# A change to a kernel

A Trainium2 kernel in raw Bass. Each change is traced through the code before it is run; then its result is given, and at the end why.

## The inputs

From the reference program:

~~~python
D_MODEL = 1024
BATCH = 1
SEQ = 256
DEPTH = 2
GRID_W = 64
HEAD_DIM = 64
EPS = 1e-6
ROPE_THETA = 10000.0
Q_BLOCK = 128
NEG_INF = -1e30
NA_HEADS = 4
NA_WIN_ROWS = 8
NA_WIN_COLS = 16
GQA_Q_HEADS = 6
GQA_KV_HEADS = 2
DIL_GROUPS = ((128, 1), (512, 4), (2048, 16))
DIL_HEADS_PER_GROUP = 2
DIL_HEADS = len(DIL_GROUPS) * DIL_HEADS_PER_GROUP
QA_W = NA_HEADS * HEAD_DIM
QB_W = GQA_Q_HEADS * HEAD_DIM
QC_W = DIL_HEADS * HEAD_DIM
KA_W = NA_HEADS * HEAD_DIM
KB_W = GQA_KV_HEADS * HEAD_DIM
KC_W = DIL_HEADS * HEAD_DIM
Q_W = QA_W + QB_W + QC_W
KV_W = KA_W + KB_W + KC_W
N_BRANCHES = 3
GATE_W = N_BRANCHES * D_MODEL
IN_W = Q_W + 2 * KV_W + GATE_W
BR_A = NA_HEADS * HEAD_DIM
BR_B = GQA_Q_HEADS * HEAD_DIM
BR_C = DIL_HEADS_PER_GROUP * HEAD_DIM
BRANCH_W = BR_A + BR_B + BR_C
FFN_DIM = 2816
N_EXPERTS = 8
TOP_K = 2
EXPERT_DIM = 3584
kernel_name = 'hybrid_gated_mixer_encoder'
_drawn_inputs = setup_inputs
def setup_inputs(seed: int = 0) -> dict:
    key = jax.random.key(seed)
    ks = jax.random.split(key, 12)
    n_dense = (DEPTH + 1) // 2
    n_moe = DEPTH // 2
    f32 = jnp.float32
    nrm = jax.random.normal
    x = nrm(ks[0], (BATCH, SEQ, D_MODEL), f32)
    norm_gains = 1.0 + 0.1 * nrm(ks[1], (DEPTH, 2, D_MODEL), f32)
    w_in = nrm(ks[2], (DEPTH, D_MODEL, IN_W), f32) * D_MODEL ** -0.5
    qk_gains = 1.0 + 0.1 * nrm(ks[3], (DEPTH, 3, 2, HEAD_DIM), f32)
    na_rpb = 0.1 * nrm(ks[4], (DEPTH, NA_HEADS, 2 * NA_WIN_ROWS - 1, 2 * NA_WIN_COLS - 1), f32)
    branch_scale = jnp.concatenate([
        jnp.full((BR_A,), BR_A ** -0.5, f32),
        jnp.full((BR_B,), BR_B ** -0.5, f32),
        jnp.full((BR_C,), BR_C ** -0.5, f32)])
    w_branch = nrm(ks[5], (DEPTH, BRANCH_W, D_MODEL), f32) * branch_scale[None, :, None]
    w_out = nrm(ks[6], (DEPTH, D_MODEL, D_MODEL), f32) * D_MODEL ** -0.5
    ffn_w_gu = nrm(ks[7], (n_dense, D_MODEL, 2 * FFN_DIM), f32) * D_MODEL ** -0.5
    ffn_w_down = nrm(ks[8], (n_dense, FFN_DIM, D_MODEL), f32) * FFN_DIM ** -0.5
    moe_router = nrm(ks[9], (n_moe, D_MODEL, N_EXPERTS), f32) * D_MODEL ** -0.5
    moe_w_gu = nrm(ks[10], (n_moe, N_EXPERTS, D_MODEL, 2 * EXPERT_DIM), f32) * D_MODEL ** -0.5
    moe_w_down = nrm(ks[11], (n_moe, N_EXPERTS, EXPERT_DIM, D_MODEL), f32) * EXPERT_DIM ** -0.5
    return {'x': x, 'norm_gains': norm_gains, 'w_in': w_in, 'qk_gains': qk_gains,
            'na_rpb': na_rpb, 'w_branch': w_branch, 'w_out': w_out,
            'ffn_w_gu': ffn_w_gu, 'ffn_w_down': ffn_w_down, 'moe_router': moe_router,
            'moe_w_gu': moe_w_gu, 'moe_w_down': moe_w_down}
def setup_inputs(seed=0):
    import zlib
    import numpy as np
    out = dict(_drawn_inputs(seed))
    spreads = {}
    factors = {}
    for name, (base, spread) in spreads.items():
        noise = np.random.default_rng([zlib.crc32(name.encode()), seed]).standard_normal(out[name].shape)
        drawn = base * np.exp(spread * noise) if base else spread * noise
        out[name] = __import__('jax').numpy.asarray(drawn.astype(out[name].dtype))
    for name, factor in factors.items():
        out[name] = (out[name] * factor).astype(out[name].dtype)
    return out
~~~

## The kernel

This version passes the check below. Parts that the changes do not touch are left out, as marked.

~~~python
from contextlib import ExitStack
import numpy as np
import concourse.bass as bass
from concourse import mybir
F32 = mybir.dt.float32
F32R = mybir.dt.float32r
I32 = mybir.dt.int32
ALU = mybir.AluOpType
ACT = mybir.ActivationFunctionType
AX_X = mybir.AxisListType.X
P = 128
SEQ, D_MODEL, DEPTH = 256, 1024, 2
BLOCKS = SEQ // P
DC = D_MODEL // P
# ... lines 15 to 17 left out
EPS = 1e-6
# ... lines 19 to 37 left out
EXPERTS, EXPERT_DIM = 8, 3584
SLOTS = 128
ROUNDS = -(-SEQ // SLOTS)
TILE = 2048
COLS = 512
# ... lines 43 to 56 left out
SCATTER_BANKS = (2, 3, 6, 7)
C_IDENT = 0
C_TRI = C_IDENT + P
# ... lines 60 to 62 left out
C_BAND = C_IOTA8 + EXPERTS
C_MOD4 = C_BAND + BLOCKS * SEQ
C_MOD16 = C_MOD4 + 4
C_COLM = C_MOD16 + 16
C_ROPE = C_COLM + GRID_W
C_END = C_ROPE + 2 * 2 * BLOCKS * HEAD
def softmax_units():
    v0 = 0
# ... lines 71 to 93 left out
    for layer in range(DEPTH):
        tiles += [("qkv", layer, n) for n in range(QKV_TILES)]
        tiles += [("gate", layer, n) for n in range(GATE_TILES)]
# ... lines 97 to 121 left out
def build(nc, x_in, norm_gains, w_in, qk_gains, na_rpb, w_branch, w_out, ffn_w_gu, ffn_w_down,
# ... lines 123 to 127 left out
    with ExitStack() as ctx:
        def sb(name, cols, dt=F32, scope=ctx):
            return scope.enter_context(nc.sbuf_tensor(name, [P, cols], dt))
# ... lines 131 to 134 left out
        def sem(name):
            return ctx.enter_context(nc.semaphore(name))
        bank = [ctx.enter_context(nc.psum_tensor(f"bank{i}", [P, 512], F32)) for i in range(8)]
        w_hi = sb("w_hi", HI_RING * TILE, F32R)
        slots = [sb_split(f"w_slot{i}", TILE) for i in range(DENSE_RING)]
        a_hi, a_lo = sb("a_hi", DC * SEQ, F32R), sb("a_lo", DC * SEQ, F32R)
# ... lines 141 to 151 stand in the diff
        head_ss = sb("head_ss", BLOCKS * QK_HEADS)
        head_rstd = sb("head_rstd", BLOCKS * QK_HEADS)
# ... lines 154 to 163 stand in the diff
            bias_sb = sb("bias_sb", BLOCKS * NA_HEADS * SEQ, F32, early)
            score_area = sb("score_area", BLOCKS * 3 * SEQ, F32, early)
            prob_area = sb("prob_area", BLOCKS * 3 * SEQ, F32, early)
# ... lines 167 to 173 stand in the diff
        v_sb = v_area[:, :].rearrange("p (b n) -> p b n", b=BLOCKS)
# ... lines 175 to 181 left out
        hT = [pair(a_hi, a_lo, DC * SEQ, SEQ), pair(b_hi, b_lo, DC * SEQ, SEQ)]
# ... lines 183 to 195 left out
        probT = probT_area[:, :].rearrange("p (c t) -> p c t", t=SEQ)
# ... lines 197 to 203 stand in the diff
        esum = exp_sum[:, :].rearrange("p (u b) -> p u b", b=BLOCKS)
        rsum = exp_rsum[:, :].rearrange("p (u b) -> p u b", b=BLOCKS)
        ident = cst[:, C_IDENT:C_IDENT + P]
        tri = cst[:, C_TRI:C_TRI + P]
# ... lines 208 to 236 stand in the diff
        lo_ready = sem("lo_ready")
        w_used = sem("w_used")
        gainT_done, gainT_ready = sem("gainT_done"), sem("gainT_ready")
        sumsq_done, rstd_ready = sem("sumsq_done"), sem("rstd_ready")
        h_ready, xT_done = sem("h_ready"), sem("xT_done")
        hT_hi_ready, hT_ready = sem("hT_hi_ready"), sem("hT_ready")
# ... lines 243 to 250 left out
        probT_done, probT_ready = sem("probT_done"), sem("probT_ready")
        pv_done, rsum_ready, o_ready = sem("pv_done"), sem("rsum_ready"), sem("o_ready")
        oT_done, oT_hi_ready, oT_ready = sem("oT_done"), sem("oT_hi_ready"), sem("oT_ready")
        sigmoid_done, y_done, y_read, merged_ready = sem("sigmoid_done"), sem("y_done"), sem("y_read"), sem("merged_ready")
        residual_done, x_ready = sem("residual_done"), sem("x_ready")
# ... lines 256 to 269 stand in the diff
        x_final, stored = sem("x_final"), sem("stored")
        block = ctx.enter_context(nc.Block())
        OVER = ROUNDS > 1
        def used(layer, kind, i):
# ... lines 274 to 279 stand in the diff
            act.wait_ge(*landed)
            if free is not None:
                act.wait_ge(w_used, free)
            nc.scalar.copy(hi_slot[n % HI_RING][:, 0:WIDTH[n]], raw[:, 0:WIDTH[n]]).then_inc(hi_ready, 1)
# ... lines 284 to 287 left out
        class Splitter:
            def __init__(self, eng, part):
                self.eng, self.part, self.next, self.next_moe = eng, part, 0, 0
            def dense(self, upto):
                for n in range(self.next, min(upto, ND)):
                    slot = n % DENSE_RING
                    if self.part == "hi":
                        split_hi(self.eng, n, (slot_landed[slot], 16 * (n // DENSE_RING + 1)), raw_slot[slot],
                                 n - HI_RING + 1 if n >= HI_RING else None)
                    else:
                        split_lo(self.eng, n, slot, n + 1)
                    self.next = n + 1
            def moe(self, item, upto):
                for j in range(self.next_moe, min(upto, MOE_TILES)):
                    n, slot = ND + j, moe_slot(j)
                    if self.part == "hi":
                        count = item * (16 * MOE_TILES // MOE_RING) + 16 * (dense_loads[slot] + j // MOE_RING + 1)
                        split_hi(self.eng, n, (slot_landed[slot], count), raw_slot[slot],
                                 item * MOE_TILES + (n - HI_RING + 1))
                    else:
                        split_lo(self.eng, n, slot, item * MOE_TILES + (n + 1))
                    self.next_moe = j + 1
                if upto >= MOE_TILES:
                    self.next_moe = 0
# ... lines 312 to 327 left out
        def _(sp):
            def source(kind, layer, n):
                def rows(w):
                    return w.rearrange("(c p) n -> p c n", p=P)
                if kind == "qkv":
                    col = n // 2 * COLS
# ... lines 334 to 338 left out
                if kind == "out":
                    return rows(w_out[layer])[:, 2 * n:2 * n + 2, :]
                if kind == "d":
# ... lines 342 to 348 stand in the diff
                    sp.wait_ge(w_used, n - DENSE_RING + 1)
                sp.dma_start(dst.rearrange("p (c n) -> p c n", c=src.shape[1]), src)\
                    .then_inc(slot_landed[n % DENSE_RING], 16)
            def load_tile(j, e):
                kind, f, half = MOE[j]
# ... lines 354 to 356 left out
                else:
                    col = f * COLS + (EXPERT_DIM if kind == "u" else 0)
# ... lines 359 to 394 left out
        def _(pool):
            steps = [0]
            def own(ins):
                steps[0] += 1
                ins.then_inc(pool_step, 1)
                pool.wait_ge(pool_step, steps[0])
            own(nc.gpsimd.memset(neg_half[:, :], -0.5))
            def load_bias(layer):
                table = na_rpb[layer, 0:1, 0, 0:1]
                for b in range(BLOCKS):
                    for half in range(P // GRID_W):
                        r = b * (P // GRID_W) + half
                        for head in range(NA_HEADS):
                            offset = (layer * NA_HEADS + head) * RPB_ROWS * RPB_COLS \
                                + (NA_WIN_ROWS - GRID_ROWS + r) * RPB_COLS + NA_WIN_COLS - GRID_W
                            src = bass.AP(table.tensor, offset,
                                          [[1, GRID_W], [RPB_COLS, GRID_ROWS], [1, GRID_W]])
                            dst = bias[half * GRID_W:(half + 1) * GRID_W, b, head, :]
# ... lines 413 to 421 stand in the diff
                own(nc.gpsimd.tensor_scalar(v, v, 1.0 / HEAD, EPS, ALU.mult, ALU.add))
                half = neg_half[:, 0:BLOCKS * (hi - lo)].rearrange("p (b h) -> p b h", b=BLOCKS)
                nc.gpsimd.tensor_tensor(hr[:, :, lo:hi], v, half, ALU.pow).then_inc(head_rstd_ready, 1)
# ... lines 425 to 431 stand in the diff
                for br in range(2):
                    groups = 2 if br == 0 else 1
                    w = HEAD // groups // 2
                    for qk in range(2):
# ... lines 436 to 439 left out
                        for half in range(2):
                            for gr in range(groups):
                                a = gr * 2 * w + half * w
                                c = gr * 2 * w + (1 - half) * w
                                last = nc.gpsimd.tensor_tensor(
# ... lines 445 to 447 left out
            def bias_mask(layer):
                pool.wait_ge(bias_loaded, 16 * BLOCKS * 2 * NA_HEADS * (layer + 1))
# ... lines 450 to 459 stand in the diff
                bias_mask(layer)
                if layer + 1 < DEPTH:
# ... lines 462 to 465 left out
            pool.wait_ge(xT_done, 4 * 2 * DEPTH)
            for b in range(BLOCKS):
# ... lines 468 to 488 stand in the diff
                for c in range(DC):
                    if c < 4:
                        act.wait_ge(xT_done, 4 * k + c + 1)
                    else:
                        act.wait_ge(hT_ready, DC * k + c - 3)
# ... lines 494 to 500 left out
                    last_tile = used(layer, "qkv", 2 * n + 1)
# ... lines 502 to 522 left out
                last_tile = used(layer, "gate", p)
# ... lines 524 to 552 left out
            for layer in range(DEPTH):
# ... lines 554 to 588 left out
                if layer % 2 == 0:
                    for s in range(FFN_STEPS):
                        gate_tile = used(layer // 2, "g", s)
                        split.dense(gate_tile + 2)
# ... lines 593 to 599 stand in the diff
            act.wait_ge(gap_ready, 1)
# ... lines 601 to 609 left out
            def expert(item, e, more):
# ... lines 611 to 626 left out
                split.moe(item, MOE_TILES)
# ... lines 628 to 635 stand in the diff
            passes(act, first_picks, expert)
        @block.vector
        def _(dve):
            steps = [0]
            def own(ins):
                steps[0] += 1
# ... lines 642 to 649 stand in the diff
                    nc.vector.tensor_copy(gainT[:, :], bank[0][:, 0:2 * DEPTH * DC]).then_inc(gainT_ready, 1)
                    dve.wait_ge(gainT_ready, 1)
                for c in range(DC):
                    dve.wait_ge(hT_hi_ready, DC * k + c + 1)
                    last = nc.vector.scalar_tensor_tensor(
# ... lines 655 to 664 left out
            def rotate(src, dst, kind, groups, b):
# ... lines 666 to 670 left out
                for gr in range(groups):
                    for half in range(2):
                        a = gr * 2 * w + half * w
                        c = gr * 2 * w + (1 - half) * w
                        last = nc.vector.tensor_tensor(
# ... lines 676 to 678 left out
                if kind == 0:
                    for kv in range(GQA_KV):
                        last = nc.vector.tensor_tensor(dst[:, kv:GQA_Q:GQA_KV, :], ra[:, kv * GQA_REP:(kv + 1) * GQA_REP, :],
# ... lines 682 to 688 stand in the diff
                    dve.wait_ge(tab_ready, layer + 1)
# ... lines 690 to 695 stand in the diff
                    nc.vector.tensor_tensor(v[:, 0:na, :], v[:, 0:na, :],
                                            qkg[:, 0, qk, :].unsqueeze(1).broadcast_to([P, na, HEAD]), ALU.mult)
                    own(rotate(v[:, na:na + nb, :], v[:, na:na + nb, :], qk, 2, b))
                    rotate(v[:, na + nb:, :], v[:, na + nb:, :], 2 + qk, 1, b).then_inc(qk_ready, 1)
                    dve.wait_ge(qk_ready, 4 * layer + 2 * qk + b + 1)
            def masked_scores(layer, u):
                tiles, _, _, kind = UNITS[u]
                n = len(tiles) * SEQ
                if kind != "B":
                    if NU * layer + u:
                        dve.wait_ge(exp_done, NU * layer + u)
                    for g in range(len(tiles)):
# ... lines 708 to 711 left out
                        if kind == "C" and DIL_GROUPS[g][1] > 1:
                            dil = DIL_GROUPS[g][1]
                            m = (mod4 if dil == 4 else mod16).unsqueeze(1).broadcast_to([P, SEQ // dil, dil])
                            for b in range(BLOCKS):
                                last = nc.vector.scalar_tensor_tensor(
# ... lines 717 to 744 left out
            def merge(layer, m):
# ... lines 746 to 757 left out
                nc.vector.tensor_tensor(gate_yc[s], c[:, 0:SEQ], gatesT[:, 2 * DC + m, :], ALU.mult).then_inc(y_read, 1)
                dve.wait_ge(y_read, k + 1)
                own(nc.vector.tensor_tensor(gate_yab[s], gate_y[s][:, 0, :], gate_y[s][:, 1, :], ALU.add))
                own(nc.vector.tensor_tensor(gate_sum[s], gate_yab[s], gate_yc[s], ALU.add))
# ... lines 762 to 767 stand in the diff
                        dve.wait_ge(residual_done, 3 * k + i + 1)
# ... lines 769 to 772 left out
            split = Splitter(dve, "lo")
            for layer in range(DEPTH):
                first = PLACE[("qkv", layer, 0)]
                split.dense(first + 2)
                norm_apply(2 * layer)
                for i in range(8):
# ... lines 779 to 787 stand in the diff
                    nc.vector.tensor_copy(qkT[:, 2 * g:2 * g + 2, :].rearrange("p c t -> p (c t)"),
# ... lines 789 to 806 left out
                if layer % 2 == 0:
# ... lines 808 to 816 stand in the diff
                        own(nc.vector.tensor_copy(hi, ffn_act[s % 2]))
                        nc.vector.tensor_tensor(lo, ffn_act[s % 2], hi, ALU.subtract).then_inc(ffn_act_ready, 1)
# ... lines 819 to 825 stand in the diff
            def greatest(logits, value, index, onehot):
                own(nc.vector.tensor_reduce(value, logits, AX_X, ALU.max))
                own(nc.vector.tensor_tensor(eq, logits, spread(value), ALU.is_ge))
                own(nc.vector.scalar_tensor_tensor(out=cand, in0=eq, scalar=-float(EXPERTS),
                                                   in1=iota8.unsqueeze(1).broadcast_to([P, BLOCKS, EXPERTS]),
# ... lines 831 to 877 stand in the diff
            def expert(item, e, more):
# ... lines 879 to 890 left out
                def add_rows(first, end):
                    for i in range(first, end):
                        dve.wait_ge(scattered, item * 4 + (i + 1))
                        v = x[:, i // 2, (i % 2) * 512:(i % 2 + 1) * 512]
                        nc.vector.tensor_tensor(v, v, bank[SCATTER_BANKS[i]][:, :], ALU.add).then_inc(banks_read, 1)
                for f in range(FBLOCKS):
                    if f:
# ... lines 898 to 912 stand in the diff
                    split.moe(item + 1, 3)
                add_rows(2, 4)
            def next_round(r):
                nc.vector.tensor_scalar(rank_t, rank_t, -float(SLOTS), None, ALU.add).then_inc(expert_rank, 1)
# ... lines 917 to 920 left out
        def _(pe):
# ... lines 922 to 932 left out
            def product(place, lhs, rhs, first, last):
                nc.tensor.matmul(place, lhs[0], rhs[0], start=first, stop=False)
                nc.tensor.matmul(place, lhs[0], rhs[1], start=False, stop=False)
# ... lines 936 to 942 stand in the diff
# ... lines 943 to 949 left out
            def project(out_ap, lhs, rhs, n):
                for c in range(n):
                    last = nc.tensor.matmul(out_ap, lhs(c), rhs(c), start=(c == 0), stop=(c == n - 1))
                return last
# ... lines 954 to 967 left out
            def prob_transposes(layer, u):
# ... lines 969 to 971 left out
                for g in range(len(tiles)):
# ... lines 973 to 975 left out
                    for kc in range(2):
                        for b in range(BLOCKS):
                            col = b * n + g * SEQ + kc * P
# ... lines 979 to 991 left out
            def attention(layer):
                x_hi, x_lo = hT[0]
# ... lines 994 to 1001 stand in the diff
                                pe.wait_ge(qkv_copied, QKV_TILES * layer + i - 3)
# ... lines 1003 to 1008 stand in the diff
# ... lines 1009 to 1014 left out
                        gate_w[0] = dense_tile("gate", layer, p, DC)
# ... lines 1016 to 1083 left out
            def rows_product(actT, w, chunks, first, last):
                for i in range(4):
                    tok, col = slice(i // 2 * P, (i // 2 + 1) * P), slice(i % 2 * 512, (i % 2 + 1) * 512)
# ... lines 1087 to 1092 left out
            def dense_ffn(layer):
                def gate_up(s):
                    for g, kind in enumerate("gu"):
                        w = dense_tile(kind, layer, s, DC)
                        if s >= 2 and g == 0:
# ... lines 1098 to 1104 stand in the diff
                def down(s):
# ... lines 1106 to 1114 left out
            for layer in range(DEPTH):
# ... lines 1116 to 1129 stand in the diff
            nc.tensor.matmul(bank[1][:, 0:EXPERTS], tri, sel[:, 0, :], start=True, stop=True)
# ... lines 1131 to 1146 left out
            def expert(item, e, more):
# ... lines 1148 to 1184 left out
                for f in range(FBLOCKS):
                    up("g", f)
                    if f:
                        act_transposes(f - 1)
# ... lines 1189 to 1197 stand in the diff
                            act_transposes(f)
                        down(f - 1, 1)
                down(FBLOCKS - 1, 0)
# ... lines 1201 to 1213 stand in the diff
    p = np.arange(P)
# ... lines 1215 to 1235 left out
        row, col, line = angles(pos // GRID_W, HEAD // 2), angles(pos % GRID_W, HEAD // 2), angles(pos, HEAD)
# ... lines 1237 to 1263 left out
~~~

## The check

Each version is built for the chip and then run in the instruction-level simulator with its race detector on. The run must end, and the outputs must be finite and agree with the reference within bounds. A version can fail by a data race, a semaphore race, a deadlock, NaN or inf, wrong values, a read of memory that it has not written, or a refusal by the build. The simulator fills memory that was never written with NaN and refuses most reads of bytes that still belong to an earlier tile.

## Change 1, to the kernel above

~~~diff
--- before.py
+++ after.py
@@ -141,11 +141,12 @@
         b_hi, b_lo = sb("b_hi", DC * SEQ, F32R), sb("b_lo", DC * SEQ, F32R)
         x_sb = sb("x_sb", BLOCKS * D_MODEL)
         h_sb = sb("h_sb", BLOCKS * D_MODEL)
-        cst = sb("cst", C_END)
+        cst = sb("cst", C_BAND)
         qk_gain = sb("qk_gain", 6 * HEAD)
         gain_rows = sb("gain_rows", P)
         gainT = sb("gainT", 2 * DEPTH * DC)
         router_sb = sb("router_sb", DC * EXPERTS)
+        router_hi, router_lo = sb("router_hi", DC * EXPERTS, F32R), sb("router_lo", DC * EXPERTS, F32R)
         neg_half = sb("neg_half", BLOCKS * QK_HEADS)
         sumsq = sb("sumsq", BLOCKS)
         rstd = sb("rstd", BLOCKS)
@@ -154,10 +155,11 @@
         neg_max = sb("neg_max", NU * BLOCKS)
         exp_sum = sb("exp_sum", NU * BLOCKS)
         exp_rsum = sb("exp_rsum", NU * BLOCKS)
-        route = sb("route", 12 * BLOCKS * EXPERTS)
+        route = sb("route", 11 * BLOCKS * EXPERTS)
         pick = sb("pick", 9 * BLOCKS)
         most = sb("most", 1, I32)
         with ExitStack() as early:
+            attn_cst = sb("attn_cst", C_END - C_BAND, F32, early)
             v_area = sb("v_area", BLOCKS * KV_W, F32, early)
             gate_area = sb("gate_area", 3 * DC * SEQ, F32, early)
             qkT_area = sb("qkT_area", QK_HEADS // 2 * SEQ, F32, early)
@@ -167,7 +169,9 @@
             probT_area = sb("probT_area", 6 * SEQ, F32, early)
             rope_tab = sb("rope_tab", 4 * 2 * BLOCKS * HEAD, F32, early)
         slots += [sb_split(f"w_slot{i}", TILE) for i in range(DENSE_RING, MOE_RING)]
-        moe_area = sb("moe_area", 2 * COLS + D_MODEL + 2 * BLOCKS * SLOTS + SEQ + 2 * BLOCKS)
+        moe_area = sb("moe_area", 2 * COLS + 2 * BLOCKS * SLOTS + 1)
+        y_hi, y_lo = sb("y_hi", D_MODEL, F32R), sb("y_lo", D_MODEL, F32R)
+        placeT = sb("placeT", SEQ, F32R)
         raw_slot = [raw[:, :] for raw, _ in slots]
         lo_slot = [lo[:, :] for _, lo in slots]
         hi_slot = [w_hi[:, s * TILE:(s + 1) * TILE] for s in range(HI_RING)]
@@ -197,7 +201,7 @@
         tab = rope_tab[:, :].rearrange("p (k s b d) -> p k s b d", k=4, s=2, b=BLOCKS)
         qkg = qk_gain[:, :].rearrange("p (a b d) -> p a b d", a=3, b=2)
         gains = gainT[:, :].rearrange("p (k c) -> p k c", c=DC)
-        router = router_sb[:, :].rearrange("p (c e) -> p c e", c=DC)
+        router, *router_parts = [v[:, :].rearrange("p (c e) -> p c e", c=DC) for v in (router_sb, router_hi, router_lo)]
         ss = head_ss[:, :].rearrange("p (b h) -> p b h", b=BLOCKS)
         hr = head_rstd[:, :].rearrange("p (b h) -> p b h", b=BLOCKS)
         nmax = neg_max[:, :].rearrange("p (u b) -> p u b", b=BLOCKS)
@@ -208,29 +212,31 @@
         ones = cst[:, C_ONES:C_ONES + P]
         iota = cst[:, C_IOTA:C_IOTA + SLOTS]
         iota8 = cst[:, C_IOTA8:C_IOTA8 + EXPERTS]
-        band = cst[:, C_BAND:C_MOD4].rearrange("p (b k) -> p b k", b=BLOCKS)
-        mod4 = cst[:, C_MOD4:C_MOD16]
-        mod16 = cst[:, C_MOD16:C_COLM]
-        colmask = cst[:, C_COLM:C_ROPE]
-        rope_cs = cst[:, C_ROPE:C_END].rearrange("p (r s b d) -> p r s b d", r=2, s=2, b=BLOCKS)
+        band = attn_cst[:, 0:C_MOD4 - C_BAND].rearrange("p (b k) -> p b k", b=BLOCKS)
+        mod4 = attn_cst[:, C_MOD4 - C_BAND:C_MOD16 - C_BAND]
+        mod16 = attn_cst[:, C_MOD16 - C_BAND:C_COLM - C_BAND]
+        colmask = attn_cst[:, C_COLM - C_BAND:C_ROPE - C_BAND]
+        rope_cs = attn_cst[:, C_ROPE - C_BAND:].rearrange("p (r s b d) -> p r s b d", r=2, s=2, b=BLOCKS)
         ffn_act = [score_area[:, i * 512:(i + 1) * 512] for i in range(2)]
         at = [0]
         def cut(n):
             at[0] += n
             return moe_area[:, at[0] - n:at[0]]
         moe_act = [cut(COLS) for _ in range(2)]
-        y_sb = cut(D_MODEL)
-        gain_row = y_sb
+        gain_row = moe_area[:, 0:D_MODEL]
         choose = cut(BLOCKS * SLOTS).rearrange("p (b t) -> p b t", b=BLOCKS)
         weigh = cut(BLOCKS * SLOTS).rearrange("p (b t) -> p b t", b=BLOCKS)
-        weighT = cut(SEQ)
-        rank_e, gate_e = cut(BLOCKS), cut(BLOCKS)
+        slot_weight = cut(1)
+        logitsT = weigh.rearrange("p b t -> p (b t)")[0:EXPERTS, :]
         def route_tile(i):
             return route[:, i * BLOCKS * EXPERTS:(i + 1) * BLOCKS * EXPERTS].rearrange("p (b e) -> p b e", b=BLOCKS)
+        lg, eq, cand, is_first, lg2, is_second, sel, gate, rank, gate_t, rank_t = [route_tile(i) for i in range(11)]
+        rank_x, gate_x = [v.rearrange("p b e -> p (b e)").rearrange("p (e b) -> p e b", b=BLOCKS) for v in (rank_t, gate_t)]
         def pick_tile(i):
             return pick[:, i * BLOCKS:(i + 1) * BLOCKS]
-        x_loaded, cst_loaded, gains_loaded = sem("x_loaded"), sem("cst_loaded"), sem("gains_loaded")
-        router_loaded = sem("router_loaded")
+        x_loaded, ident_loaded, gains_loaded, cst_loaded = sem("x_loaded"), sem("ident_loaded"), sem("gains_loaded"), sem("cst_loaded")
+        router_loaded, router_hi_ready, router_ready = sem("router_loaded"), sem("router_hi_ready"), sem("router_ready")
+        logitsT_done, logitsT_ready = sem("logitsT_done"), sem("logitsT_ready")
         qk_gain_loaded, bias_loaded = sem("qk_gain_loaded"), sem("bias_loaded")
         slot_landed = [sem(f"slot{i}_landed") for i in range(MOE_RING)]
         hi_ready = sem("hi_ready")
@@ -256,14 +262,14 @@
         ffn_silu_done, ffn_act_ready = sem("ffn_silu_done"), sem("ffn_act_ready")
         logits_done, gap_ready, gap_exp, sel_ready, rank_done, most_ready = (
             sem("logits_done"), sem("gap_ready"), sem("gap_exp"), sem("sel_ready"), sem("rank_done"), sem("most_ready"))
-        expert_cols, choose_ready, picked_done, picked_ready = (
-            sem("expert_cols"), sem("choose_ready"), sem("picked_done"), sem("picked_ready"))
+        choose_ready, weigh_ready, picked_done, picked_ready = (
+            sem("weigh_ready"), sem("choose_ready"), sem("picked_done"), sem("picked_ready"))
         picked_hi, act_hi = sem("picked_hi"), sem("act_hi")
         gain_row_loaded, h_scaled = sem("gain_row_loaded"), sem("h_scaled")
         banks_read = sem("banks_read")
-        weighT_done, weighT_ready = sem("weighT_done"), sem("weighT_ready")
+        placeT_done, placeT_ready = sem("placeT_done"), sem("placeT_ready")
         silu_done, act_ready, actT_done, actT_ready = sem("silu_done"), sem("act_ready"), sem("actT_done"), sem("actT_ready")
-        ytok_ready, scattered = sem("ytok_ready"), sem("scattered")
+        y_hi_ready, y_ready, scattered = sem("y_hi_ready"), sem("y_ready"), sem("scattered")
         dve_step = sem("dve_step")
         pool_step = sem("pool_step")
         expert_rank = sem("expert_rank")
@@ -274,6 +280,8 @@
             return PLACE[(kind, layer, i)] + 1
         def moe_used(item, j):
             return item * MOE_TILES + (ND + j + 1)
+        def ffn_bank(s, g):
+            return bank[g] if s == 0 else bank[4 + 2 * (s % 2) + g]
         def moe_slot(j):
             return slot_order[j % MOE_RING]
         def split_hi(act, n, landed, raw, free):
@@ -342,7 +350,18 @@
                     return rows(ffn_w_down[layer])[:, 2 * n:2 * n + 2, :]
                 col = n * FFN_COLS + (FFN if kind == "u" else 0)
                 return rows(ffn_w_gu[layer])[:, :, col:col + FFN_COLS]
+            for b in range(BLOCKS):
+                sp.dma_start(x[:, b, :], x_in[b * P:(b + 1) * P, :]).then_inc(x_loaded, 16)
+            sp.dma_start(cst[:, C_IDENT:C_TRI], constants[:, C_IDENT:C_TRI]).then_inc(ident_loaded, 16)
+            sp.dma_start(gain_rows[0:2 * DEPTH * DC, :], norm_gains.rearrange("l k (c p) -> (l k c) p", p=P))\
+                .then_inc(gains_loaded, 16)
             for n, tile in enumerate(DENSE):
+                if n == 2:
+                    sp.dma_start(qk_gain[:, :], qk_gains.rearrange("l a b d -> l (a b d)")[0].partition_broadcast(P))\
+                        .then_inc(qk_gain_loaded, 16)
+                    sp.dma_start(attn_cst[:, :], constants[:, C_BAND:]).then_inc(cst_loaded, 16)
+                    sp.dma_start(cst[:, C_TRI:], constants[:, C_TRI:C_BAND]).then_inc(cst_loaded, 16)
+                    sp.dma_start(router, moe_router[0].rearrange("(c p) e -> p c e", p=P)).then_inc(router_loaded, 16)
                 src = source(*tile)
                 dst = raw_slot[n % DENSE_RING][:, 0:int(np.prod(src.shape[1:]))]
                 if n >= DENSE_RING:
@@ -413,9 +432,11 @@
                             pool.dma_start(dst.rearrange("p (r c) -> p r c", c=GRID_W), src)\
                                 .then_inc(bias_loaded, 16)
             def norm_power(k):
-                pool.wait_ge(sumsq_done, BLOCKS * (k + 1))
-                own(nc.gpsimd.tensor_scalar(sumsq[:, :], sumsq[:, :], 1.0 / D_MODEL, EPS, ALU.mult, ALU.add))
-                nc.gpsimd.tensor_tensor(rstd[:, :], sumsq[:, :], neg_half[:, 0:BLOCKS], ALU.pow).then_inc(rstd_ready, 1)
+                for b in range(BLOCKS):
+                    col = slice(b, b + 1)
+                    pool.wait_ge(sumsq_done, BLOCKS * k + b + 1)
+                    own(nc.gpsimd.tensor_scalar(sumsq[:, col], sumsq[:, col], 1.0 / D_MODEL, EPS, ALU.mult, ALU.add))
+                    nc.gpsimd.tensor_tensor(rstd[:, col], sumsq[:, col], neg_half[:, col], ALU.pow).then_inc(rstd_ready, 1)
             def head_power(layer, lo, hi, pieces):
                 pool.wait_ge(ss_done, 8 * layer + pieces)
                 v = ss[:, :, lo:hi]
@@ -425,7 +446,7 @@
             def rope_tables(layer):
                 pool.wait_ge(qk_gain_loaded, 16 * (layer + 1))
                 if layer == 0:
-                    pool.wait_ge(cst_loaded, 16)
+                    pool.wait_ge(cst_loaded, 2 * 16)
                 else:
                     pool.wait_ge(qk_ready, 4 * layer)
                 last = None
@@ -450,10 +471,11 @@
                 v = bias_sb[:, :].rearrange("p (n c) -> p n c", c=GRID_W)
                 nc.gpsimd.tensor_tensor(v, v, colmask.unsqueeze(1).broadcast_to([P, v.shape[1], GRID_W]),
                                         ALU.add).then_inc(bias_ready, 1)
-            load_bias(0)
             for layer in range(DEPTH):
                 first = PLACE[("qkv", layer, 0)]
                 norm_power(2 * layer)
+                if layer == 0:
+                    load_bias(0)
                 rope_tables(layer)
                 head_power(layer, 0, Q_HEADS, 4)
                 head_power(layer, Q_HEADS, QK_HEADS, 8)
@@ -468,21 +490,15 @@
                 nc.gpsimd.tensor_tensor(h[:, b, :], h[:, b, :], gain_row, ALU.mult).then_inc(h_scaled, 1)
         @block.scalar
         def _(act):
-            act.dma_start(x, x_in.rearrange("(b p) n -> p b n", p=P)).then_inc(x_loaded, 16)
-            act.dma_start(gain_rows[0:2 * DEPTH * DC, :], norm_gains.rearrange("l k (c p) -> (l k c) p", p=P))\
-                .then_inc(gains_loaded, 16)
-            act.dma_start(cst[:, :], constants).then_inc(cst_loaded, 16)
             for_gain = qk_gains.rearrange("l a b d -> l (a b d)")
-            act.dma_start(qk_gain[:, :], for_gain[0].partition_broadcast(P)).then_inc(qk_gain_loaded, 16)
-            act.dma_start(router, moe_router[0].rearrange("(c p) e -> p c e", p=P)).then_inc(router_loaded, 16)
             split = Splitter(act, "hi")
             def norm_squares(k):
-                if k == 0:
-                    act.wait_ge(x_loaded, 16)
                 for b in range(BLOCKS):
+                    if k == 0:
+                        act.wait_ge(x_loaded, 16 * (b + 1))
                     if k:
                         act.wait_ge(x_ready, 4 * (k - 1) + 2 * (b + 1))
-                        act.wait_ge(rstd_ready, k)
+                        act.wait_ge(rstd_ready, BLOCKS * k)
                     nc.scalar.activation(h[:, b, :], x[:, b, :], ACT.Square,
                                          accum_out=sumsq[:, b:b + 1]).then_inc(sumsq_done, 1)
             def hT_hi(k):
@@ -593,7 +609,7 @@
                         act.wait_ge(w_used, gate_tile)
                         if s >= 2:
                             act.wait_ge(ffn_act_ready, s - 1)
-                        nc.scalar.activation(ffn_act[s % 2], bank[4 + 2 * (s % 2)][:, :], ACT.Silu)\
+                        nc.scalar.activation(ffn_act[s % 2], ffn_bank(s, 0)[:, :], ACT.Silu)\
                             .then_inc(ffn_silu_done, 1)
                     split.dense(used(layer // 2, "d", FFN_STEPS - 1))
             split.moe(0, 2)
@@ -628,8 +644,10 @@
                 if more:
                     split.moe(item + 1, 2)
                 act.wait_ge(w_used, moe_used(item, MOE_TILES - 1))
+                act.wait_ge(placeT_ready, item + 1)
                 for g in range(2):
-                    nc.scalar.copy(y_sb[:, g * 512:(g + 1) * 512], bank[g][:, :]).then_inc(ytok_ready, 1)
+                    nc.scalar.activation(y_hi[:, g * 512:(g + 1) * 512], bank[g][:, :], ACT.Copy,
+                                         scale=slot_weight).then_inc(y_hi_ready, 1)
                 if more:
                     split.moe(item + 1, 3)
                     picked_hi_part(item + 1)
@@ -642,8 +660,8 @@
                 ins.then_inc(dve_step, 1)
                 dve.wait_ge(dve_step, steps[0])
             def norm_apply(k):
-                dve.wait_ge(rstd_ready, k + 1)
                 for b in range(BLOCKS):
+                    dve.wait_ge(rstd_ready, BLOCKS * k + b + 1)
                     nc.vector.tensor_scalar(h[:, b, :], x[:, b, :], rstd[:, b:b + 1], None, ALU.mult).then_inc(h_ready, 1)
                 if k == 0:
                     dve.wait_ge(gainT_done, 1)
@@ -682,7 +700,7 @@
                                                        rb[:, kv * GQA_REP:(kv + 1) * GQA_REP, :], ALU.add)
                     return last
                 return nc.vector.tensor_tensor(dst, ra, rb, ALU.add)
-            def qk_norm_rope(layer, qk):
+            def qk_norm_rope(layer, qk, splits_to):
                 dve.wait_ge(head_rstd_ready, 2 * layer + qk + 1)
                 dve.wait_ge(qkv_copied, QKV_TILES * layer + 4 * (qk + 1))
                 if qk == 0:
@@ -690,6 +708,8 @@
                 lo = 0 if qk == 0 else Q_HEADS
                 na, nb, ncc = NA_HEADS, (GQA_Q if qk == 0 else GQA_KV), DIL_HEADS
                 for b in range(BLOCKS):
+                    if b:
+                        split.dense(splits_to)
                     v = qk_sb[:, b, lo * HEAD:(lo + na + nb + ncc) * HEAD].rearrange("p (h d) -> p h d", d=HEAD)
                     own(nc.vector.tensor_tensor(v, v, hr[:, b, lo:lo + na + nb + ncc].unsqueeze(2)
                                                 .broadcast_to([P, na + nb + ncc, HEAD]), ALU.mult))
@@ -762,6 +782,11 @@
                 own(nc.vector.tensor_copy(mergedT[0][:, m, :], gate_sum[s]))
                 nc.vector.tensor_tensor(mergedT[1][:, m, :], gate_sum[s], mergedT[0][:, m, :], ALU.subtract)\
                     .then_inc(merged_ready, 1)
+            def split_router():
+                dve.wait_ge(router_loaded, 16)
+                nc.vector.tensor_copy(router_hi[:, :], router_sb[:, :]).then_inc(router_hi_ready, 1)
+                dve.wait_ge(router_hi_ready, 1)
+                nc.vector.tensor_tensor(router_lo[:, :], router_sb[:, :], router_hi[:, :], ALU.subtract).then_inc(router_ready, 1)
             def add_residual(k, last_tile):
                 for i in range(4):
                     if i < 3:
@@ -779,9 +804,9 @@
                     split.dense(used(layer, "qkv", i // 2 * 2 + 1) + 2)
                     head_sums(layer, i)
                     if i == 5:
-                        qk_norm_rope(layer, 0)
+                        qk_norm_rope(layer, 0, used(layer, "qkv", 6) + 1)
                 split.dense(used(layer, "qkv", QKV_TILES - 1) + 2)
-                qk_norm_rope(layer, 1)
+                qk_norm_rope(layer, 1, used(layer, "gate", 0) + 1)
                 split.dense(used(layer, "gate", EARLY_PAIRS - 1) + 2)
                 for g in range(QK_HEADS // 4):
                     dve.wait_ge(qkT_done, QK_HEADS // 4 * layer + g + 1)
@@ -808,9 +833,11 @@
                     for s in range(FFN_STEPS):
                         up_tile = used(layer // 2, "u", s)
                         split.dense(up_tile + 2)
+                        if layer == 0 and s == 0:
+                            split_router()
                         dve.wait_ge(ffn_silu_done, s + 1)
                         dve.wait_ge(w_used, up_tile)
-                        own(nc.vector.tensor_tensor(ffn_act[s % 2], ffn_act[s % 2], bank[5 + 2 * (s % 2)][:, :], ALU.mult))
+                        own(nc.vector.tensor_tensor(ffn_act[s % 2], ffn_act[s % 2], ffn_bank(s, 1)[:, :], ALU.mult))
                         if s >= 2:
                             dve.wait_ge(w_used, used(layer // 2, "d", s - 2))
                         hi, lo = [v[:, s % 2].rearrange("p j t -> p (j t)") for v in ffn_actT]
@@ -819,7 +846,6 @@
                     last_tile = used(layer // 2, "d", FFN_STEPS - 1)
                     split.dense(last_tile + 2)
                     add_residual(2 * layer + 1, last_tile)
-            lg, eq, cand, first, lg2, second, sel, gate, rank, gate_t, rank_t, cnt = [route_tile(i) for i in range(12)]
             v0, i0, v1, i1, gap, ex, den, w0, w1 = [pick_tile(i) for i in range(9)]
             def spread(v):
                 return v.unsqueeze(2).broadcast_to([P, BLOCKS, EXPERTS])
@@ -831,47 +857,46 @@
                                                    op0=ALU.mult, op1=ALU.add))
                 own(nc.vector.tensor_reduce(index, cand, AX_X, ALU.min))
                 own(nc.vector.tensor_tensor(onehot, cand, spread(index), ALU.is_equal))
-            split.moe(0, 1)
+            dve.wait_ge(logitsT_done, 1)
+            nc.vector.tensor_copy(logitsT, bank[0][0:EXPERTS, 0:SEQ]).then_inc(logitsT_ready, 1)
             dve.wait_ge(logits_done, 1)
-            own(nc.vector.tensor_copy(lg, bank[0][:, 0:BLOCKS * EXPERTS].rearrange("p (b e) -> p b e", b=BLOCKS)))
-            greatest(lg, v0, i0, first)
-            own(nc.vector.scalar_tensor_tensor(out=lg2, in0=first, scalar=-3e38, in1=lg, op0=ALU.mult, op1=ALU.add))
-            greatest(lg2, v1, i1, second)
+            own(nc.vector.tensor_copy(lg, bank[0][:, SEQ:SEQ + BLOCKS * EXPERTS].rearrange("p (b e) -> p b e", b=BLOCKS)))
+            greatest(lg, v0, i0, is_first)
+            own(nc.vector.scalar_tensor_tensor(out=lg2, in0=is_first, scalar=-3e38, in1=lg, op0=ALU.mult, op1=ALU.add))
+            greatest(lg2, v1, i1, is_second)
             nc.vector.tensor_tensor(gap, v1, v0, ALU.subtract).then_inc(gap_ready, 1)
-            nc.vector.tensor_tensor(sel, first, second, ALU.add).then_inc(sel_ready, 1)
+            nc.vector.tensor_tensor(sel, is_first, is_second, ALU.add).then_inc(sel_ready, 1)
             split.moe(0, 2)
             dve.wait_ge(gap_exp, 1)
             own(nc.vector.tensor_scalar(den, ex, 1.0, None, ALU.add))
             own(nc.vector.reciprocal(w0, den))
             own(nc.vector.tensor_tensor(w1, ex, w0, ALU.mult))
-            own(nc.vector.tensor_tensor(first, first, spread(w0), ALU.mult))
-            own(nc.vector.tensor_tensor(second, second, spread(w1), ALU.mult))
-            own(nc.vector.tensor_tensor(gate, first, second, ALU.add))
+            own(nc.vector.tensor_tensor(is_first, is_first, spread(w0), ALU.mult))
+            own(nc.vector.tensor_tensor(is_second, is_second, spread(w1), ALU.mult))
+            own(nc.vector.tensor_tensor(gate, is_first, is_second, ALU.add))
             dve.wait_ge(rank_done, 1)
             own(nc.vector.scalar_tensor_tensor(out=rank, in0=bank[1][:, 0:BLOCKS * EXPERTS].rearrange("p (b e) -> p b e", b=BLOCKS),
                                                scalar=1000.0, in1=sel, op0=ALU.add, op1=ALU.mult))
-            by_expert = lambda v: v.rearrange("p b e -> p (b e)").rearrange("p (e b) -> p e b", b=BLOCKS)
-            rank_x, gate_x = by_expert(rank_t), by_expert(gate_t)
             nc.vector.tensor_copy(gate_x, gate.rearrange("p b e -> p e b")).then_inc(banks_read, 4)
             own(nc.vector.tensor_scalar(rank_x, rank.rearrange("p b e -> p e b"), -1000.0, None, ALU.add))
             nc.vector.tensor_reduce(most[:, 0:1], bank[1][:, BLOCKS * EXPERTS:(BLOCKS + 1) * EXPERTS],
                                     AX_X, ALU.max).then_inc(most_ready, 1)
-            def chosen(item, e):
-                nc.vector.tensor_copy(rank_e, rank_x[:, e, :])
-                nc.vector.tensor_copy(gate_e, gate_x[:, e, :]).then_inc(expert_cols, 1)
-                dve.wait_ge(expert_cols, item + 1)
-                for b in range(BLOCKS):
-                    nc.vector.tensor_scalar(choose[:, b, :], iota, rank_e[:, b:b + 1], None, ALU.is_equal)
-                    last = nc.vector.tensor_scalar(weigh[:, b, :], iota, rank_e[:, b:b + 1], gate_e[:, b:b + 1],
-                                                   ALU.is_equal, ALU.mult)
-                last.then_inc(choose_ready, 1)
+            def over_slots(v):
+                return v.unsqueeze(2).broadcast_to([P, BLOCKS, SLOTS])
+            def choose_tokens(item, e):
+                nc.vector.tensor_tensor(choose, iota.unsqueeze(1).broadcast_to([P, BLOCKS, SLOTS]),
+                                        over_slots(rank_x[:, e, :]), ALU.is_equal).then_inc(choose_ready, 1)
+            def weigh_tokens(item, e):
+                dve.wait_ge(choose_ready, item + 1)
+                nc.vector.tensor_tensor(weigh, choose, over_slots(gate_x[:, e, :]), ALU.mult).then_inc(weigh_ready, 1)
             def picked_lo_part(item):
                 for g in range(2):
                     hi, lo = [v[:, 4 * g:4 * g + 4, :].rearrange("p c t -> p (c t)") for v in pickedT]
                     dve.wait_ge(picked_hi, item * 2 + (g + 1))
                     nc.vector.tensor_tensor(lo, bank[4 + g][:, :], hi, ALU.subtract).then_inc(picked_ready, 1)
             def first_picks(item):
-                chosen(item, 0)
+                choose_tokens(item, 0)
+                weigh_tokens(item, 0)
                 split.moe(item, 2)
                 picked_lo_part(item)
                 split.moe(item, 3)
@@ -898,15 +923,25 @@
                         act_split(f - 1)
                     act_product(f)
                     if f == 0:
-                        dve.wait_ge(weighT_done, item + 1)
-                        nc.vector.tensor_copy(weighT, bank[7][:, 0:SEQ]).then_inc(weighT_ready, 1)
+                        dve.wait_ge(placeT_done, item + 1)
+                        nc.vector.tensor_copy(placeT[:, :], bank[7][:, 0:SEQ])
+                        nc.vector.tensor_reduce(slot_weight, bank[7][:, SEQ:], AX_X, ALU.add).then_inc(placeT_ready, 1)
                     if f == 1 and more:
-                        chosen(item + 1, e + 1)
+                        choose_tokens(item + 1, e + 1)
+                    if f == 3 and more:
+                        weigh_tokens(item + 1, e + 1)
                 split.moe(item, MOE_PLACE[("d", FBLOCKS - 2, 0)] + 1 + 2)
                 act_split(FBLOCKS - 1)
                 split.moe(item, MOE_TILES)
                 if more:
                     split.moe(item + 1, 2)
+                dve.wait_ge(placeT_ready, item + 1)
+                for g in range(2):
+                    col = slice(g * 512, (g + 1) * 512)
+                    dve.wait_ge(y_hi_ready, item * 2 + (g + 1))
+                    nc.vector.scalar_tensor_tensor(out=y_lo[:, col], in0=bank[g][:, :], scalar=slot_weight,
+                                                   in1=y_hi[:, col], op0=ALU.mult, op1=ALU.subtract).then_inc(y_ready, 1)
+                if more:
                     picked_lo_part(item + 1)
                 add_rows(0, 2)
                 if more:
@@ -936,7 +971,7 @@
                 return nc.tensor.matmul(place, lhs[1], rhs[0], start=False, stop=last)
             def norm_transposes(k):
                 if k == 0:
-                    pe.wait_ge(cst_loaded, 16)
+                    pe.wait_ge(ident_loaded, 16)
                     pe.wait_ge(gains_loaded, 16)
                     rows = 2 * DEPTH * DC
                     nc.tensor.transpose(bank[0][:, 0:rows], gain_rows[0:rows, :], ident[0:rows, 0:rows]).then_inc(gainT_done, 1)
@@ -994,8 +1029,6 @@
                 for n in range(QKV_TILES // 2):
                     for half in range(2):
                         w = dense_tile("qkv", layer, 2 * n + half, 4)
-                        if n == 0:
-                            pe.wait_ge(hT_ready, DC * 2 * layer + 4 * (half + 1))
                         for b in range(BLOCKS):
                             i = 2 * n + b
                             if i >= 4 and half == 0:
@@ -1003,6 +1036,8 @@
                             for c in range(4):
                                 rows = 4 * half + c
                                 tok = slice(b * P, (b + 1) * P)
+                                if n == 0 and b == 0:
+                                    pe.wait_ge(hT_ready, DC * 2 * layer + rows + 1)
                                 last = product(bank[i % 4][:, :], (x_hi[:, rows, tok], x_lo[:, rows, tok]),
                                                (w[0][:, c, :], w[1][:, c, :]), rows == 0, rows == DC - 1)
                             if half and b == 0:
@@ -1098,7 +1133,9 @@
                             pe.wait_ge(ffn_act_ready, s - 1)
                         for j in range(2):
                             for c in range(DC):
-                                last = product(bank[4 + 2 * (s % 2) + g][:, j * SEQ:(j + 1) * SEQ],
+                                if s == 0 and g == 0 and j == 0:
+                                    pe.wait_ge(hT_ready, DC * (2 * layer + 1) + c + 1)
+                                last = product(ffn_bank(s, g)[:, j * SEQ:(j + 1) * SEQ],
                                                (w[0][:, c, j * P:(j + 1) * P], w[1][:, c, j * P:(j + 1) * P]),
                                                (hT[1][0][:, c, :], hT[1][1][:, c, :]), c == 0, c == DC - 1)
                         last.then_inc(w_used, 1)
@@ -1116,14 +1153,18 @@
                 norm_transposes(2 * layer)
                 attention(layer)
                 norm_transposes(2 * layer + 1)
-                pe.wait_ge(hT_ready, DC * (2 * layer + 2))
                 if layer % 2 == 0:
                     dense_ffn(layer)
-            pe.wait_ge(router_loaded, 16)
+            pe.wait_ge(router_ready, 1)
+            for c in range(DC):
+                pe.wait_ge(hT_ready, DC * (2 * DEPTH - 1) + c + 1)
+                last = product(bank[0][0:EXPERTS, 0:SEQ], [v[:, c, :] for v in router_parts],
+                               [v[:, c, :] for v in hT[1]], c == 0, c == DC - 1)
+            last.then_inc(logitsT_done, 1)
+            pe.wait_ge(logitsT_ready, 1)
             for b in range(BLOCKS):
-                last = project(bank[0][:, b * EXPERTS:(b + 1) * EXPERTS],
-                               lambda c: hT[1][c % 2][:, c // 2, b * P:(b + 1) * P].bitcast(F32),
-                               lambda c: router[:, c // 2, :], 2 * DC)
+                last = nc.tensor.transpose(bank[0][:, SEQ + b * EXPERTS:SEQ + (b + 1) * EXPERTS],
+                                           logitsT[:, b * P:(b + 1) * P], ident[0:EXPERTS, 0:EXPERTS])
             last.then_inc(logits_done, 1)
             pe.wait_ge(sel_ready, 1)
             sel = route_tile(6)
@@ -1189,9 +1230,11 @@
                     up("u", f)
                     if f == 0:
                         pe.wait_ge(banks_read, item * 4 + 4)
-                        for b in range(BLOCKS):
-                            last = nc.tensor.transpose(bank[7][:, b * P:(b + 1) * P], weigh[:, b, :], ident)
-                        last.then_inc(weighT_done, 1)
+                        pe.wait_ge(weigh_ready, item + 1)
+                        for i, table in enumerate((choose, weigh)):
+                            for b in range(BLOCKS):
+                                last = nc.tensor.transpose(bank[7][:, i * SEQ + b * P:i * SEQ + (b + 1) * P], table[:, b, :], ident)
+                        last.then_inc(placeT_done, 1)
                     else:
                         down(f - 1, 0)
                         if f == FBLOCKS - 1:
@@ -1201,13 +1244,13 @@
                 down(FBLOCKS - 1, 1)
                 if more:
                     gather(item + 1)
-                pe.wait_ge(weighT_ready, item + 1)
                 for i in range(4):
                     if i < 2:
-                        pe.wait_ge(ytok_ready, item * 2 + i + 1)
-                    nc.tensor.matmul(bank[SCATTER_BANKS[i]][:, :], weighT[:, (i // 2) * P:(i // 2 + 1) * P],
-                                     y_sb[:, (i % 2) * 512:(i % 2 + 1) * 512], start=True, stop=True)\
-                        .then_inc(scattered, 1)
+                        pe.wait_ge(y_ready, item * 2 + i + 1)
+                    for y in (y_hi, y_lo):
+                        last = nc.tensor.matmul(bank[SCATTER_BANKS[i]][:, :], placeT[:, (i // 2) * P:(i // 2 + 1) * P],
+                                                y[:, (i % 2) * 512:(i % 2 + 1) * 512], start=y is y_hi, stop=y is y_lo)
+                    last.then_inc(scattered, 1)
             passes(pe, first_picks, expert)
 def constant_table():
     t = np.zeros((P, C_END), np.float32)
~~~

### Trace

**Step 1. The hunks, in order.**
- Buffers: `cst` shrinks to `C_BAND`. New are `router_hi/lo`, early `attn_cst`, `y_hi/y_lo` and `placeT`. `moe_area` is 1537 columns and `route` has 11 tiles.
- Views: the masks move to `attn_cst`, `gain_row` to `moe_area[:, 0:1024]`, and `logitsT` lies inside `weigh`.
- Semaphores: `ident_loaded`, `router_*`, `logitsT_*`, `weigh_ready`, `placeT_*`, `y_hi_ready`, `y_ready`.
- `ffn_bank`: step 0 of the FFN uses banks 0 and 1.
- SP: it issues the start loads, with x as two DMAs on `x_loaded`.
- Pool: `norm_power` works per block, `cst_loaded` is awaited at 32, and `load_bias(0)` comes later.
- ACT: x is awaited per block, and y is scaled by `slot_weight`.
- DVE: per-block `norm_apply`, `split_router`, logits path, `choose_tokens`/`weigh_tokens`, `placeT`, `y_lo`.
- PE: finer `hT_ready` waits, router product and transposes, two transposed tables, hi/lo scatter.

**Step 2. Space and cuts.** The cuts are 512 + 512 + 256 + 256 + 1 = 1537 columns, equal to `moe_area`. The early peak changes by +128 - 16 = 112 columns, since 1108 columns only move from `cst` to `attn_cst`. The late peak changes by -1108 + 128 - 16 + (1537 + 2048 + 256 - 2820) = +25 columns. Growth is below 0.5 KiB, and the total cannot be formed.

**Step 3. Constants.** PE now waits only on `ident_loaded`. Is `tri` loaded when PE reads it? Pool waits `cst_loaded` at `2 * 16`, the whole total of both DMAs, before the rope tables. DVE waits `tab_ready, layer + 1`, and PE's later work depends on DVE. The same chain covers `iota8`, `band` and `mod4`.

**Step 4. Norms.** Pool incs `rstd_ready` once per block. DVE waits 1 and 2 for k=0, and 7 and 8 for k=3. ACT waits `BLOCKS * k` before rewriting `sumsq`. Pool on column 0 beside ACT on column 1 touches different bytes.

**Step 5. x loads.** SP runs `sp.dma_start(x[:, b, :], ...).then_inc(x_loaded, 16)` for b=0 and b=1 with nothing between. ACT runs `act.wait_ge(x_loaded, 16 * (b + 1))`, so b=0 waits for 16 and reads `x[:, 0, :]`. Both DMAs can be in flight. Can 16 arrive without block 0? The Trainium skill, under why a DMA increments by 16, says that each participating engine posts its own +1, and that two DMAs in flight sharing one semaphore can satisfy the earlier wait before the earlier data has landed. For example, 15 increments of DMA 0 and one of DMA 1 make 16. Being on one SP queue does not close this, since completion there is not FIFO. No wait of SP stands between them, and the wait for 32 comes only at b=1, after the Square of block 0 has been issued. Taken alone, this is a wait that different increments can meet.

**Step 6. Other shared DMA counts.** `bias_loaded` is awaited at the full count for each layer. `cst_loaded` is awaited at its full 32. A dense slot is reloaded only after `w_used`, with one semaphore per slot. The x wait is the only new printed partial count over two DMAs.

**Step 7. Finer hT waits and banks.** The qkv product for b=0 waits `rows + 1`, from 1 to 8; b=1 follows in each half. In the FFN, s=0 writes bank 0 while the last chunks may still be read. The banks of `norm_transposes` are left out, so their separation is not shown directly. The old qkv wait of 4 chunks already let PE write banks 0 to 3 with chunks 4 to 7 outstanding, which points to banks 4 to 7 for the transposes. FFN s=1 uses banks 6 and 7 after all eight waits of s=0. The destination banks of `down` are also left out; `down(0)` needs the split activation, whose DVE source reads bank 1 first.

**Step 8. Router.** `split_router` waits `router_loaded` and incs `router_ready`. The product is `[8, 256]` in bank 0. DVE copies it after `logitsT_done`, PE transposes 8x128 blocks into columns 256 to 271 after `logitsT_ready`, and DVE reads those after `logits_done`. The shapes fit. `logitsT` is overwritten only by the later `weigh_tokens`.

**Step 9. Choose and weigh.** The swapped strings in `sem("weigh_ready"), sem("choose_ready")` only name two distinct semaphores. For item 0, choose incs to 1, and weigh waits 1 and incs to 1. At f=1 of item 0, choose is rewritten: DVE already waited `placeT_done` 1 at f=0, so PE's transposes, and its gather before them, are finished. At f=3 weigh is rewritten and reaches 2, which PE requires at f=0 of item 1. `gate_x` is complete because weigh waits on a later DVE instruction. How a new round waits on `expert_rank` is left out.

**Step 10. Place and y.** Bank 7 holds choose in 0:256 and weigh in 256:512, and PE waits `banks_read` 4, then 8. The reduction gives one weight per slot. The removed `weighT_ready` wait is covered: DVE waits `placeT_ready` before it incs `y_ready`, and PE waits that. ACT reads bank g, incs `y_hi_ready`, and only then does DVE read the same bank, so no collision follows. PE reaches the next item's down after both `y_ready` waits. The scatter is F32R on both sides, with start on `y_hi` and stop on `y_lo`. The next `y_hi` write waits `w_used` of PE work behind that scatter.

**Step 11. Splits and gain row.** `used(qkv,6) + 1` is first+8, already reached at i=5 by `used(qkv,5) + 2`, so no new wait arises there. `moe_act` can follow `gain_row` because the first silu depends on the gather of scaled h; the wait on `h_scaled` itself is left out.

**Step 12. Weighing.** No certain deadlock, wrong value or unwritten read was found. The one likely fault is the `x_loaded` wait at 16 over two unordered DMAs. It comes early on ACT, so it would likely be met first, as a semaphore race. The main doubt is whether the detector treats two DMAs of one SP queue as ordered; if it does, the version would likely pass. The forecast is a semaphore race.

Verdict before the run: it fails with a semaphore race (chance of passing: 39 in 100).

### Result

The version passed the check.

## Why change 1 passed

A near version failed with a data race:

~~~text
PsumBankConflict: PSUM bank conflict (core 0): PE WRITE(bank4) and the earlier Activation READ(bank4) both use PSUM bank 4, partitions 0-31, and nothing orders them: the earlier instruction is Activation instruction #133 and engine PE is only synchronized with Activation instructions through #129.
Prior Instruction I-1546 : ACT Activation wait:S[hT_ready]>=9 out=[dt.float32r@b_hi_set+1024:[[2048, 128], [1, 256]]] in=[dt.float32@bank4_set+256:[[512, 128], [1, 256]], 0, dt.float32@gainT_set+12:[[32, 128], [1, 1]], 0] func=ActivationFunctionType.Copy  update:S[hT_hi_ready]++1
[cut]
~~~

From that version to this one:

~~~diff
--- before.py
+++ after.py
@@ -281,4 +281,6 @@
         def moe_used(item, j):
             return item * MOE_TILES + (ND + j + 1)
+        def ffn_bank(s, g):
+            return bank[g] if s == 0 else bank[4 + 2 * (s % 2) + g]
         def moe_slot(j):
             return slot_order[j % MOE_RING]
@@ -608,5 +610,5 @@
                         if s >= 2:
                             act.wait_ge(ffn_act_ready, s - 1)
-                        nc.scalar.activation(ffn_act[s % 2], bank[4 + 2 * (s % 2)][:, :], ACT.Silu)\
+                        nc.scalar.activation(ffn_act[s % 2], ffn_bank(s, 0)[:, :], ACT.Silu)\
                             .then_inc(ffn_silu_done, 1)
                     split.dense(used(layer // 2, "d", FFN_STEPS - 1))
@@ -836,5 +838,5 @@
                         dve.wait_ge(ffn_silu_done, s + 1)
                         dve.wait_ge(w_used, up_tile)
-                        own(nc.vector.tensor_tensor(ffn_act[s % 2], ffn_act[s % 2], bank[5 + 2 * (s % 2)][:, :], ALU.mult))
+                        own(nc.vector.tensor_tensor(ffn_act[s % 2], ffn_act[s % 2], ffn_bank(s, 1)[:, :], ALU.mult))
                         if s >= 2:
                             dve.wait_ge(w_used, used(layer // 2, "d", s - 2))
@@ -1134,5 +1136,5 @@
                                 if s == 0 and g == 0 and j == 0:
                                     pe.wait_ge(hT_ready, DC * (2 * layer + 1) + c + 1)
-                                last = product(bank[4 + 2 * (s % 2) + g][:, j * SEQ:(j + 1) * SEQ],
+                                last = product(ffn_bank(s, g)[:, j * SEQ:(j + 1) * SEQ],
                                                (w[0][:, c, j * P:(j + 1) * P], w[1][:, c, j * P:(j + 1) * P]),
                                                (hT[1][0][:, c, :], hT[1][1][:, c, :]), c == 0, c == DC - 1)
~~~

The easiest place to break was the first FFN product of layer 0. PE now waits chunk by chunk, `pe.wait_ge(hT_ready, DC * (2 * layer + 1) + c + 1)`, so its first product starts at `hT_ready` 9, when only chunk 0 of the second norm is finished.

The near version put that product in `bank[4 + 2 * (s % 2) + g]`, which is bank 4. The message shows Activation #133 reading `bank4_set+256` into `b_hi_set+1024`. That is chunk 4, since 4 times 256 is 1024, and `gainT_set+12` is 8 + 4. That read also waits only for `hT_ready` 9, and PE was synchronized with Activation only through #129.

The deciding line is `return bank[g] if s == 0 else bank[4 + 2 * (s % 2) + g]`. Step 0 writes banks 0 and 1, and its ACT and DVE readers use the same helper. By the end of the first group, c=7 has waited for 16, so step 1 may use banks 6 and 7 and step 2 may use banks 4 and 5.

The message supplies the checker's rule: accesses by two engines to one bank and partition range need an order. The Trainium skill's PSUM page says that such a collision on the chip raises an error and corrupts data, even at disjoint columns. The near version was not run on a chip.

The trace in hindsight. Step 5 went wrong as a forecast. It took `act.wait_ge(x_loaded, 16 * (b + 1))` over two loads on `x_loaded` to be something the check reports. The check accepted it. How the race detector treats two DMAs of one SP queue was assumed, and step 12 named that doubt without settling it; no printed line settles it.

The Trainium skill's DMA page says that increments of a second DMA in flight can fill the first one's count. On a chip the passing version is not run.

Step 7 reached the real risk. Its inference from the old qkv wait was too wide: with chunks 4 to 7 outstanding only n=0, half 0 could run, and its `bank[i % 4]` with i = 0 and 1 is banks 0 and 1, not banks 0 to 3. That still covers the two banks of `ffn_bank` at s=0, but it does not place the transposes in banks 4 to 7. The step rightly placed the end of all eight waits before s=1. It did not say what `ffn_bank` is for: with the wait at 9 and ACT's `act.wait_ge(hT_ready, DC * k + c - 3)` also at 9 for c=4, bank 4 would have been unordered.

To carry over. When one wait for all chunks becomes a wait per chunk, check that the first product's output bank is not one from which later chunks are still being read. Keep a DMA count hazard taken from a skill page apart from the forecast of what the checker reports.
